# A change to a kernel

A Trainium2 kernel in raw Bass for eight cores. Each change is traced through the code before it is run; then its result is given, and at the end why.

## The inputs

From the reference program:

~~~python
D_MODEL = 1024
BATCH = 2
SEQ = 8192
DEPTH = 1
CHUNK = 64
N_LEFT_CHUNKS = 8
BAND = (N_LEFT_CHUNKS + 1) * CHUNK
MIX_WIDTH = D_MODEL
CONV_WIDTH = MIX_WIDTH // 2
ATTN_WIDTH = MIX_WIDTH - CONV_WIDTH
HEAD_DIM = 64
N_HEADS = ATTN_WIDTH // HEAD_DIM
CONV_KERNEL = 31
MAX_REL = 128
D_FF = 2816
FFN_CONV_KERNEL = 3
IN_COLS = 2 * CONV_WIDTH + 3 * ATTN_WIDTH
EPS = 1e-6
NEG_INF = -1e30
kernel_name = "chunk_causal_conformer_hybrid_block"
def setup_inputs(seed: int = 0) -> dict:
    key = jax.random.key(seed)
    ks = jax.random.split(key, 20)
    L = DEPTH
    nrm = jax.random.normal
    f32 = jnp.float32
    return {
        "x": nrm(ks[0], (BATCH, SEQ, D_MODEL), f32),
        "norm_mix_pre": 1.0 + 0.05 * nrm(ks[1], (L, D_MODEL), f32),
        "w_in": nrm(ks[2], (L, D_MODEL, IN_COLS), f32) * D_MODEL ** -0.5,
        "conv_dw_w": nrm(ks[3], (L, CONV_KERNEL, CONV_WIDTH), f32) * CONV_KERNEL ** -0.5,
        "conv_dw_b": 0.01 * nrm(ks[4], (L, CONV_WIDTH), f32),
        "conv_ln_g": 1.0 + 0.05 * nrm(ks[5], (L, CONV_WIDTH), f32),
        "conv_ln_b": 0.01 * nrm(ks[6], (L, CONV_WIDTH), f32),
        "rel_bias": 0.5 * nrm(ks[7], (L, N_HEADS, 2 * MAX_REL + 1), f32),
        "w_out": nrm(ks[8], (L, MIX_WIDTH, D_MODEL), f32) * MIX_WIDTH ** -0.5,
        "norm_mix_post": 1.0 + 0.05 * nrm(ks[9], (L, D_MODEL), f32),
        "norm_ffn_pre": 1.0 + 0.05 * nrm(ks[10], (L, D_MODEL), f32),
        "w_up": nrm(ks[11], (L, D_MODEL, 2 * D_FF), f32) * D_MODEL ** -0.5,
        "ffn_dw_w": nrm(ks[12], (L, FFN_CONV_KERNEL, 2 * D_FF), f32) * FFN_CONV_KERNEL ** -0.5,
        "ffn_dw_b": 0.01 * nrm(ks[13], (L, 2 * D_FF), f32),
        "w_down": nrm(ks[14], (L, D_FF, D_MODEL), f32) * D_FF ** -0.5,
        "norm_ffn_post": 1.0 + 0.05 * nrm(ks[15], (L, D_MODEL), f32),
    }
~~~

## The kernel

This version passes the check below. Parts that the changes do not touch are left out, as marked.

~~~python
import numpy as np
from contextlib import ExitStack
import concourse.bass as bass
import concourse.mybir as mybir
from concourse.bass_utils import run_bass_kernel_spmd
F32 = mybir.dt.float32
BF16 = mybir.dt.bfloat16
AF = mybir.ActivationFunctionType
ALU = mybir.AluOpType
D = 1024
NT = 21
NQ = 17
QC = NQ * 128
OWN = 2048
DFF = 2816
EPS = 1e-6
NB = 53200
GR = 128
FINE, FINE_END = 9216, 12288
NH = 260
NO = 257
class Sched:
    def __init__(self, nc, es):
        self.nc = nc
        self.es = es
        self.eng = {"pe": nc.tensor, "act": nc.scalar, "dve": nc.vector,
                    "pool": nc.gpsimd, "sp": nc.sync}
        self.sem = {e: es.enter_context(nc.semaphore("s_" + e)) for e in self.eng}
# ... lines 29 to 31 left out
        self.rd = {}
# ... lines 33 to 47 left out
        row = 16384 if name == "ps" else NB * 4
        off = (int(ap.offset) * esz) % row
        free = sorted([(s * esz, n) for s, n in dims[1:] if n > 1 and s != 0], reverse=True)
        runs = []
        def walk(o, d):
            span = sum(s * (n - 1) for s, n in d) + esz
            full = esz
            for s, n in d:
                full *= n
            if not d or full * 2 >= span or span <= 2 * GR:
                runs.append((o, o + span))
                return
            s, n = d[0]
            for i in range(n):
                walk(o + i * s, d[1:])
# ... lines 63 to 74 left out
    def _need(self, e, tok, out):
        if tok is None:
            return
        sem, name, val, peng = tok
        if peng == "pe" and e == "pe":
            return
        if self.known[e].get(name, 0) >= val:
            return
        cur = out.get(name)
        if cur is None or cur[2] < val:
            out[name] = tok
    def _emit_waits(self, e, need):
        kn = self.known[e]
        for name, tok in need.items():
            if kn.get(name, 0) >= tok[2]:
                continue
            self.eng[e].wait_ge(tok[0], tok[2])
            kn[name] = tok[2]
            for n, v in self.snap.get((name, tok[2]), {}).items():
                if kn.get(n, 0) < v:
                    kn[n] = v
# ... lines 96 to 110 left out
    def _record(self, tok, rc, wc):
        for c in rc:
            r = self.rd.get(c)
            if r is None:
                r = self.rd[c] = {}
            cur = r.get(tok[1])
            if cur is None or cur[2] < tok[2]:
                r[tok[1]] = tok
        for c in wc:
            self.wr[c] = tok
            self.rd[c] = {}
    def _cl(self, aps):
        out = []
        for a in aps:
            out += self.cells(a)
        return out
    def op(self, e, fn, reads=(), writes=()):
        rc, wc = self._cl(reads), self._cl(writes)
        self._deps(e, rc, wc)
        ins = fn(self.eng[e])
        self.cnt[e] += 1
        ins.then_inc(self.sem[e], 1)
        tok = (self.sem[e], "s_" + e, self.cnt[e], e)
        self.snap[(tok[1], tok[2])] = dict(self.known[e])
        self._record(tok, rc, wc)
        self.ninst[e] += 1
    def mm(self, fn, reads=(), writes=(), last=True):
        e = "pe"
        rc, wc = self._cl(reads), self._cl(writes)
        self._deps(e, rc, wc)
        ins = fn(self.eng[e])
        self.ninst[e] += 1
        tok = (self.sem[e], "s_pe", self.cnt[e] + 1, e)
        if last:
            self.cnt[e] += 1
            ins.then_inc(self.sem[e], 1)
            self.snap[(tok[1], tok[2])] = dict(self.known[e])
        self._record(tok, rc, wc)
    def dma(self, q, slot, fn, reads=(), writes=()):
        if slot not in self.dsem:
            self.dsem[slot] = [self.es.enter_context(self.nc.semaphore("d_" + slot)), 0]
        rc, wc = self._cl(reads), self._cl(writes)
        self._deps(q, rc, wc, self.dlast.get(slot))
        ins = fn(self.eng[q])
        ds = self.dsem[slot]
        ins.then_inc(ds[0], 16)
        ds[1] += 16
        tok = (ds[0], "d_" + slot, ds[1], None)
        self.dlast[slot] = tok
        self.snap[(tok[1], tok[2])] = dict(self.known[q])
        self._record(tok, rc, wc)
def cat(*lists):
    out = []
    for l in lists:
        out += list(l)
    return out
def build_program():
    nc = bass.Bass("TRN2", target_bir_lowering=False)
    dr = lambda name, shape, dt=F32, kind="ExternalInput": nc.dram_tensor(name, shape, dt, kind=kind).ap()
# ... lines 170 to 184 left out
    h1s = nc.dram_tensor("h1s", [OWN, D], F32).ap()
    scr1 = nc.dram_tensor("scr1", [4, 128, 8, NH], BF16).ap()
    scr2 = nc.dram_tensor("scr2", [4, 8, 128, 288], BF16).ap()
    with ExitStack() as es:
        S = Sched(nc, es)
        big = es.enter_context(nc.sbuf_tensor("big", [128, NB], F32))
        PS = es.enter_context(nc.psum_tensor("ps", [128, 8, 512], F32))
        def view(off, shape, dt):
            n = int(np.prod(shape))
            nb = n * (4 if dt == F32 else 2)
            assert off % 4 == 0 and nb % 4 == 0 and off + nb <= NB * 4, (off, nb)
            ap = big[:, off // 4:(off + nb) // 4]
            if dt != F32:
                ap = ap.bitcast(dt)
            if len(shape) == 2:
                ap = ap.rearrange("p (a b) -> p a b", a=shape[0])
            elif len(shape) == 3:
                ap = ap.rearrange("p (a b c) -> p a b c", a=shape[0], b=shape[1])
            return ap
        ident_f = view(0, [128], F32)
        ident_b = view(512, [128], BF16)
        smat = view(768, [128], BF16)
        gbA = view(1024, [1024], F32)
# ... lines 208 to 211 left out
        nh1 = view(10308, [1], F32)
        rden = view(10312, [8], F32)
        stat = view(10344, [448], F32)
        stat_i = [0]
        def newstat():
            i = stat_i[0]
            stat_i[0] += 1
            assert stat_i[0] <= 448
            return stat[:, i:i + 1]
        E = view(12288, [8, 1024], BF16)
        kT = view(28672, [4, 13 * 128], BF16)
        V1 = view(41984, [13, 8, 65], BF16)
        qT = [view(55552 + i * 4096, [4, 512], BF16) for i in range(2)]
        qh = view(63744, [4, 32], BF16)
        pT_ring = [view(64000 + i * 2048, [2, 512], BF16) for i in range(3)]
        attn_tok = view(70144, [4, 512], BF16)
        T = [view(64000 + i * 10240, [40, 16, 8], BF16) for i in range(2)]
        hin = view(84480, [4, 8, NH], BF16)
        cs = view(74240, [32, NO], BF16)
        attn_outT = view(90752, [4, QC], BF16)
        conv_outT = view(108160, [4, QC], BF16)
        hglu = view(108160, [4, 8, NH], BF16)
        cf = view(108160, [32, NO], F32)
        stage = view(125568, [4, 8, NO], BF16)
        mvr = [view(142080 + i * 1152, [NO], F32) for i in range(2)]
        cb_ring = [view(144384 + i * 1152, [2, NO], BF16) for i in range(3)]
        csq_ring = [view(147840 + i * 1152, [2, NO], BF16) for i in range(3)]
        etmp = [view(143360 + i * 2560, [640], F32) for i in range(3)]
        uT = {2: view(124800, [8, 512], BF16), 1: view(132992, [8, 128], BF16), 0: view(135040, [8, 512], BF16)}
        for i in range(3):
            uT[3 + i] = view(176256 + i * 8192, [8, 512], BF16)
        W_qkv = view(151680, [8, 1536], BF16)
        wsh = view(200832, [160, 8], BF16)
        mexp = view(203392, [16, 8], BF16)
        W_glu = view(12288, [8, 1024], BF16)
        xring = [view(28672 + i * 4096, [1024], F32) for i in range(4)]
# ... lines 248 to 258 left out
        NRING, PF = 8, 6
# ... lines 260 to 266 left out
        w_in_v = w_in_d.rearrange("(k p) c -> p k c", p=128)
        slot_of = lambda w: 12 if w == 0 else (w - 1) % 12
        psb = lambda b: PS[:, b, :]
        psb16 = lambda b: PS[:, b, :].bitcast(BF16)
        ring_i = [0]
        def nbank(n=6):
            i = ring_i[0] % n
            ring_i[0] += 1
            return i
        def rstd_from(ssq, out, n_feat):
            tmp = newstat()
            S.op("pool", lambda e: e.tensor_scalar(out=tmp, in0=ssq, scalar1=1.0 / n_feat, scalar2=EPS, op0=ALU.mult, op1=ALU.add),
                 [ssq], [tmp])
            S.op("pool", lambda e: e.tensor_tensor(out=out, in0=tmp, in1=nh1, op=ALU.pow), [tmp, nh1], [out])
# ... lines 281 to 284 left out
        def x_dma(w):
            i = pos[w] % 4
            S.dma("sp", "xt%d" % i, lambda e: e.dma_start(out=xring[i], in_=xw[w * 128:(w + 1) * 128, :]), [], [xring[i]])
        def s1a(w):
            i = pos[w] % 4
            xt, ub = xring[i], ubr[i]
            ssq, r = newstat(), newstat()
            S.op("act", lambda e: e.activation(out=junk1, in_=xt, func=AF.Square, accum_out=ssq), [xt], [junk1, ssq])
            rstd_from(ssq, r, D)
            S.op("dve", lambda e: e.scalar_tensor_tensor(out=ub, in0=xt, scalar=r, in1=gbA, op0=ALU.mult, op1=ALU.mult),
                 [xt, r, gbA], [ub])
        def s1b(w):
            ub = ubr[pos[w] % 4]
            pt = psb16(6 + pos[w] % 2)
            for k in range(8):
                S.mm(lambda e, k=k: e.transpose(out=pt[:, k * 128:(k + 1) * 128], in_=ub[:, k * 128:(k + 1) * 128], identity=ident_b),
                     [ub[:, k * 128:(k + 1) * 128], ident_b], [pt], last=(k == 7))
        def s1c(w):
            pt = psb16(6 + pos[w] % 2)
            g = grp_of(w)
            j = w - g0_of[g]
            dst = uT[g][:, :, j * 128:(j + 1) * 128]
            S.op("act", lambda e: e.copy(out=dst, in_=pt.rearrange("p (k t) -> p k t", k=8)), [pt], [dst])
        for w in order[:4]:
            x_dma(w)
        S.dma("act", "c_g0", lambda e: e.dma_start(out=gbA, in_=gvec_d[0:1, :].partition_broadcast(128)), [], [gbA])
        S.dma("act", "c_id", lambda e: e.dma_start(out=ident_f, in_=ident_d), [], [ident_f])
        S.op("pool", lambda e: e.memset(nh1, -0.5), [], [nh1])
        for k in range(8):
            S.dma("pool", "wg%d" % k, lambda e, k=k: e.dma_start(out=W_glu[:, k, :], in_=w_in_v[:, k, 0:1024]), [], [W_glu[:, k, :]])
        S.op("dve", lambda e: e.tensor_copy(out=ident_b, in_=ident_f), [ident_f], [ident_b])
        for w in order[:4]:
            s1a(w)
        for w in order[4:8]:
            x_dma(w)
        S.dma("act", "c_flag", lambda e: e.dma_start(out=flag, in_=flag_d), [], [flag])
        S.dma("act", "c_cvt", lambda e: e.dma_start(out=cvt, in_=cvt_d.rearrange("p (a b) -> p a b", a=3)), [], [cvt])
        S.dma("act", "c_fdw", lambda e: e.dma_start(out=fdw, in_=fdw_d.rearrange("p (a b) -> p a b", a=44)), [], [fdw])
        for w in order[:4]:
            s1b(w)
            s1c(w)
        for w in order[4:6]:
            s1a(w)
        nxt = [8, 6, 4, 4]
        def adv_dma():
            if nxt[0] < len(order):
                x_dma(order[nxt[0]])
                nxt[0] += 1
        def adv_a():
            if nxt[1] < len(order):
                s1a(order[nxt[1]])
                nxt[1] += 1
        def hookfn(lim):
            def f():
                if nxt[2] < lim:
                    w = order[nxt[2]]
                    nxt[2] += 1
                    s1b(w)
                    s1c(w)
                    adv_a()
                    adv_dma()
            return f
        def glu(g, hook, first=False):
            lo = 96 if g == 1 else 0
            N = 32 if g == 1 else 512
            n0 = 0 if g == 1 else 4 + 64 * (g - 2)
            nn = N // 8
            rhs = lambda k: uT[g][:, k, lo:lo + N]
            def fin(c, bg, bv):
                sg = sigr[c % 2][:, :N]
                S.op("act", lambda e: e.activation(out=sg, in_=psb(bg)[:, :N], func=AF.Sigmoid), [psb(bg)], [sg])
                dst = hglu[:, c, :, n0:n0 + nn]
                S.op("dve", lambda e: e.tensor_tensor(out=dst.rearrange("p s n -> p n s"), in0=psb(bv)[:, :N].rearrange("p (n s) -> p n s", s=8),
                                                      in1=sg.rearrange("p (n s) -> p n s", s=8), op=ALU.mult), [psb(bv), sg], [dst])
            def blk(col, b, ks):
                for k in ks:
                    S.mm(lambda e, k=k: e.matmul(psb(b)[:, :N], lhsT=W_glu[:, k, col:col + 128], rhs=rhs(k), start=(k == 0), stop=(k == 7)),
                         [W_glu[:, k, col:col + 128], rhs(k)], [psb(b)], last=(k == 7))
            cols = [((4 + c) * 128, c * 128) for c in range(4)]
            if first:
                banks = [nbank() for _ in range(6)]
                for k in range(8):
                    for j in range(6):
                        blk(cols[j // 2][j % 2], banks[j], [k])
                for c in range(3):
                    fin(c, banks[2 * c], banks[2 * c + 1])
                    hook()
                cs_ = [3]
            else:
                cs_ = [0, 1, 2, 3]
            for c in cs_:
                bg, bv = nbank(), nbank()
                blk(cols[c][0], bg, range(8))
                if g != 1:
                    hook()
                blk(cols[c][1], bv, range(8))
                fin(c, bg, bv)
                if c % 2 == 0 or g == 1:
                    hook()
                if g == 5:
                    S.dma("sp", "hst%d" % c, lambda e, c=c: e.dma_start(out=scr1[c], in_=hglu[:, c, :, :]), [hglu[:, c, :, :]], [("scr1", c)])
                    S.dma("sp", "hld%d" % c, lambda e, c=c: e.dma_start(
                        out=hin[:, c, :, :], in_=scr1[c].rearrange("(b c) s n -> (c s) b n", c=16)), [("scr1", c)], [hin[:, c, :, :]])
        def build_T(cc):
            dst = T[cc % 2]
            S.op("dve", lambda e: e.tensor_tensor(out=dst, in0=wsh[:, cc * 40:(cc + 1) * 40, :].unsqueeze(2).to_broadcast([128, 40, 16, 8]),
                                                  in1=mexp.unsqueeze(1).to_broadcast([128, 40, 16, 8]), op=ALU.mult), [wsh, mexp], [dst])
        glu(2, hookfn(9), first=True)
        for k in range(8):
            S.dma("pool", "wq%d" % k, lambda e, k=k: e.dma_start(out=W_qkv[:, k, :], in_=w_in_v[:, k, 1024:2560]), [], [W_qkv[:, k, :]])
        S.dma("pool", "c_wsh", lambda e: e.dma_start(out=wsh, in_=wsh_d.rearrange("p (a b) -> p a b", b=8)), [], [wsh])
        S.dma("pool", "c_mexp", lambda e: e.dma_start(out=mexp, in_=mexp_d.rearrange("p (a b) -> p a b", b=8)), [], [mexp])
        S.dma("pool", "c_smat", lambda e: e.dma_start(out=smat, in_=smat_d), [], [smat])
        glu(1, hookfn(9))
        while nxt[2] < 9:
            hookfn(9)()
        glu(3, hookfn(13))
        while nxt[2] < 13:
            hookfn(13)()
        glu(4, hookfn(17))
        while nxt[2] < 17:
            hookfn(17)()
        build_T(0)
        build_T(1)
        glu(5, hookfn(21))
        while nxt[2] < 21:
            hookfn(21)()
        S.op("pool", lambda e: e.memset(V1[:, :, :, 64:65], 1.0), [], [V1])
        for a, b in ((0, 4), (12, 13)):
            S.op("pool", lambda e, a=a, b=b: e.tensor_scalar(out=V1[:, a:b, :, 64:65], in0=V1[:, a:b, :, 64:65], scalar1=flag, scalar2=1e-30,
                                                             op0=ALU.mult, op1=ALU.max), [V1[:, a:b, :, 64:65], flag], [V1[:, a:b, :, 64:65]])
        def build_E(h):
            et = etmp[h % 3]
            S.dma("sp", "et%d" % (h % 3), lambda e: e.dma_start(out=et, in_=biasT_d[h]), [], [et])
            S.op("act", lambda e: e.activation(out=E[:, h, 0:640], in_=et, func=AF.Exp), [et], [E[:, h, 0:640]])
            S.op("pool", lambda e: e.tensor_copy(out=E[:, h, 640:1024], in_=E[:, h, 0:384]), [E[:, h, 0:384]], [E[:, h, 640:1024]])
        flip = [0, True]
        def evac(dst, src, eng=None):
            if eng is None:
                eng = ("dve", "act")[flip[0] % 2] if flip[1] else "dve"
                flip[0] += 1
            if eng == "act":
                S.op("act", lambda e: e.copy(out=dst, in_=src), [src], [dst])
            else:
                S.op("dve", lambda e: e.tensor_copy(out=dst, in_=src), [src], [dst])
        def proj(g, lo, N, col, bank):
            b = bank()
            for k in range(8):
                S.mm(lambda e, k=k: e.matmul(psb(b)[:, :N], lhsT=W_qkv[:, k, col:col + 128], rhs=uT[g][:, k, lo:lo + N], start=(k == 0), stop=(k == 7)),
                     [W_qkv[:, k, col:col + 128], uT[g][:, k, lo:lo + N]], [psb(b)], last=(k == 7))
            return b
        def qkv(g, bank, eng=None):
            nt = 1 if g == 1 else 4
            N = nt * 128
            w0 = g0_of[g]
            for c in range(4):
                b = proj(g, 0, N, 512 + c * 128, bank)
                if g == 0:
                    evac(kT[:, c, 12 * 128:13 * 128], psb(b)[:, 0:128], eng)
                    evac(kT[:, c, 0:384], psb(b)[:, 128:512], eng)
                else:
                    s = slot_of(w0) * 128
                    evac(kT[:, c, s:s + N], psb(b)[:, :N], eng)
                yield
            if g >= 1:
                for c in range(4):
                    if g == 1:
                        b = proj(g, 96, 32, c * 128, bank)
                        evac(qh[:, c, :], psb(b)[:, :32], eng)
                    else:
                        b = proj(g, 0, 512, c * 128, bank)
                        evac(qT[g % 2][:, c, :], psb(b)[:, :], eng)
                    yield
            if g == 4:
                S.op("pool", lambda e: e.memset(V1[:, 0:4, :, 64:65], 1.0), [], [V1[:, 0:4, :, 64:65]])
            for j in range(nt):
                b = bank()
                for k in range(8):
                    S.mm(lambda e, k=k: e.matmul(psb(b), lhsT=uT[g][:, k, j * 128:(j + 1) * 128], rhs=W_qkv[:, k, 1024:1536], start=(k == 0), stop=(k == 7)),
                         [W_qkv[:, k, 1024:1536], uT[g][:, k, j * 128:(j + 1) * 128]], [psb(b)], last=(k == 7))
                evac(V1[:, slot_of(w0 + j), :, 0:64], psb(b).rearrange("p (h d) -> p h d", h=8), eng)
                yield
        hcount = [0]
        for g in (0, 1, 2):
            for _ in qkv(g, nbank):
                hcount[0] += 1
                if hcount[0] % 3 == 0 and hcount[0] // 3 <= 8:
                    build_E(hcount[0] // 3 - 1)
        def conv_stats(u):
            for j in range(2):
                blk = 2 * u + j
                for bank, src in ((6, cb_ring[u % 3]), (7, csq_ring[u % 3])):
                    S.mm(lambda e, bank=bank, src=src, j=j: e.matmul(psb(bank)[:, :NO], lhsT=smat, rhs=src[:, j, :], start=(blk == 0), stop=(blk == 31)),
                         [smat, src[:, j, :]], [psb(bank)], last=(j == 1))
        for u in range(16):
            cc = u // 4
            if u % 4 == 0 and cc >= 2:
                build_T(cc)
            pr = u % 3
            for j in range(2):
                bl = (2 * u + j) % 8
                for m in range(5):
                    S.mm(lambda e, j=j, bl=bl, m=m: e.matmul(
                        PS[:, 2 * pr + j, (m // 4):NO], lhsT=T[cc % 2][:, bl * 5 + m, :, :].rearrange("p c r -> p (c r)"),
                        rhs=hin[:, cc, bl, (3 - m if m < 4 else 0):(3 - m + NO if m < 4 else NO - 1)], start=(m == 0), stop=(m == 4)),
                         [T[cc % 2][:, bl * 5 + m, :, :], hin[:, cc, bl, :]], [psb(2 * pr + j)], last=(j == 1 and m == 4))
            pp = PS[:, 2 * pr:2 * pr + 2, 0:NO]
            c2 = cf[:, 2 * u:2 * u + 2, :]
            S.op("dve", lambda e: e.tensor_tensor(out=c2, in0=pp, in1=cvt[:, 0, 2 * u:2 * u + 2].unsqueeze(2).to_broadcast([128, 2, NO]), op=ALU.add),
                 [pp, cvt], [c2])
            for j in range(2):
                S.op("act", lambda e, j=j: e.activation(out=csq_ring[u % 3][:, j, :], in_=PS[:, 2 * pr + j, 0:NO], func=AF.Square,
                                                        bias=cvt[:, 0, 2 * u + j:2 * u + j + 1]), [psb(2 * pr + j), cvt], [csq_ring[u % 3][:, j, :]])
            S.op("dve", lambda e: e.tensor_copy(out=cb_ring[u % 3], in_=c2), [c2], [cb_ring[u % 3]])
            if u >= 2:
                conv_stats(u - 2)
        conv_stats(14)
        conv_stats(15)
        mean, var = mvr
        S.op("act", lambda e: e.mul(out=mean, in_=psb(6)[:, :NO], mul=1.0 / 512), [psb(6)], [mean])
        S.op("dve", lambda e: e.tensor_tensor(out=var, in0=mean, in1=mean, op=ALU.mult), [mean], [var])
        S.op("dve", lambda e: e.scalar_tensor_tensor(out=var, in0=psb(7)[:, :NO], scalar=1.0 / 512, in1=var, op0=ALU.mult, op1=ALU.subtract),
             [psb(7), var], [var])
        S.op("dve", lambda e: e.tensor_scalar(out=var, in0=var, scalar1=0.0, scalar2=EPS, op0=ALU.max, op1=ALU.add), [var], [var])
        S.op("act", lambda e: e.activation(out=var, in_=var, func=AF.Ln), [var], [var])
        S.op("act", lambda e: e.activation(out=var, in_=var, func=AF.Exp, scale=-0.5), [var], [var])
        rstdv = var
        def center(q):
            z = cf[:, 4 * q:4 * q + 4, :]
            S.op("pool", lambda e: e.tensor_tensor(out=z, in0=z, in1=mean.unsqueeze(1).to_broadcast([128, 4, NO]), op=ALU.subtract), [z, mean], [z])
        def scale(q):
            z = cf[:, 4 * q:4 * q + 4, :]
            S.op("dve", lambda e: e.tensor_tensor(out=z, in0=z, in1=rstdv.unsqueeze(1).to_broadcast([128, 4, NO]), op=ALU.mult), [z, rstdv], [z])
        def silu(cc):
            for b in range(8 * cc, 8 * cc + 8):
                S.op("act", lambda e, b=b: e.activation(out=cs[:, b, :], in_=cf[:, b, :], func=AF.Silu, scale=cvt[:, 1, b:b + 1], bias=cvt[:, 2, b:b + 1]),
                     [cf[:, b, :], cvt], [cs[:, b, :]])
        def cs_store(cc):
            S.dma("sp", "cst%d" % cc, lambda e: e.dma_start(out=scr2[cc].rearrange("b q n -> q b n")[:, :, 0:NO], in_=cs[:, 8 * cc:8 * cc + 8, :]),
                  [cs[:, 8 * cc:8 * cc + 8, :]], [("scr2", cc)])
        def stage_ld(cc):
            S.dma("sp", "cld%d" % cc, lambda e: e.dma_start(out=stage[:, cc, :, :],
                                                            in_=scr2[cc].rearrange("b (c r) n -> (b c) r n", r=8)[:, :, 0:NO]),
                  [("scr2", cc)], [stage[:, cc, :, :]])
        def reorder(cc, g):
            src = stage[:, cc, :, 1 + 64 * g:65 + 64 * g]
            dst = conv_outT[:, cc, 128 + 512 * g:128 + 512 * (g + 1)]
            S.op("pool", lambda e: e.tensor_copy(out=dst.rearrange("p (n r) -> p r n", r=8), in_=src), [src], [dst])
        def reorder_h():
            S.op("pool", lambda e: e.memset(conv_outT[:, :, 0:126], 0.0), [], [conv_outT[:, :, 0:126]])
            S.op("pool", lambda e: e.tensor_copy(out=conv_outT[:, :, 126:128], in_=stage[:, :, 6:8, 0:1].rearrange("p c r n -> p c (r n)")),
                 [stage[:, :, 6:8, 0:1]], [conv_outT[:, :, 126:128]])
        hooks = {}
        def at(step, f, *a):
            hooks.setdefault(step, []).append(lambda: f(*a))
        for q in range(8):
            at(1 + q, center, q)
            at(4 + q, scale, q)
        SIL = 15
        for cc in range(4):
            at(SIL, silu, cc)
        for cc in range(4):
            at(SIL, cs_store, cc)
            at(SIL + 4 + cc, stage_ld, cc)
        at(SIL + 12, reorder_h)
        for g in range(4):
            for cc in range(4):
                at(SIL + 13 + g * 4 + cc, reorder, cc, g)
        QL = 32
        S.op("pool", lambda e: e.memset(attn_outT[:, :, 0:128 - QL], 0.0), [], [attn_outT[:, :, 0:128 - QL]])
        sp2 = [PS[:, 0:2, :], PS[:, 2:4, :]]
        obank = [psb(6), psb(7)]
        gen_i = [0]
        def gbank():
            gen_i[0] += 1
            return 4 + gen_i[0] % 2
        PACKS = [(4, [(0, 0, 1), (5, 1, 3)]), (3, [(1, 0, 2), (6, 2, 2)]), (2, [(2, 0, 3), (7, 3, 1)]), (1, [(3, 0, 4)]), (0, [(4, 0, 4)])]
        atok = lambda h: attn_tok[:, :, h * 64:(h + 1) * 64]
        for hp in range(4):
            pp = sp2[hp % 2]
            pT = pT_ring[hp % 3]
            for hh in range(2):
                p0 = hh * 64
                for j in range(5):
                    kk = slot_of(4 - j) * 128
                    S.mm(lambda e, hh=hh, p0=p0, j=j, kk=kk: e.matmul(pp[:, hh, j * QL:(j + 1) * QL], lhsT=kT[p0:p0 + 64, hp, kk:kk + 128],
                                                                      rhs=qh[p0:p0 + 64, hp, :], start=(j == 0), stop=(j == 4), skip_group_check=True),
                         [kT[:, hp, kk:kk + 128], qh[:, hp, :]], [pp[:, hh, :]], last=(j == 4 and hh == 1))
            px = pT[:, :, 0:5 * QL]
            S.op("act", lambda e: e.activation(out=px, in_=pp[:, :, 0:5 * QL], func=AF.Exp, scale=0.125), [pp], [px])
            ev = E[:, 2 * hp:2 * hp + 2, 0:640].rearrange("p h (j x) -> p h j x", x=128)[:, :, :, 128 - QL:128]
            px4 = px.rearrange("p h (j x) -> p h j x", x=QL)
            S.op("dve", lambda e: e.tensor_tensor(out=px4, in0=px4, in1=ev, op=ALU.mult), [px, E[:, 2 * hp:2 * hp + 2, 0:640]], [px])
            for hh in range(2):
                h = 2 * hp + hh
                for j in range(5):
                    S.mm(lambda e, hh=hh, h=h, j=j: e.matmul(obank[hh][0:QL, 0:65], lhsT=pT[:, hh, j * QL:(j + 1) * QL], rhs=V1[:, slot_of(4 - j), h, :],
                                                             start=(j == 0), stop=(j == 4), skip_group_check=True),
                         [px, V1[:, slot_of(4 - j), h, :]], [obank[hh]], last=(j == 4))
                rd = rden[0:QL, hh * 4:hh * 4 + 1]
                S.op("dve", lambda e, hh=hh, rd=rd: e.reciprocal(out=rd, in_=obank[hh][0:QL, 64:65]), [obank[hh]], [rden])
                S.op("dve", lambda e, hh=hh, rd=rd, h=h: e.tensor_tensor(out=attn_tok[0:QL, 0, h * 64:(h + 1) * 64], in0=obank[hh][0:QL, 0:64],
                                                                        in1=rd.to_broadcast([QL, 64]), op=ALU.mult),
                     [obank[hh], rden], [attn_tok[:, 0, h * 64:(h + 1) * 64]])
        b = gbank()
        for c in range(4):
            S.mm(lambda e, c=c: e.transpose(out=psb16(b)[:, c * QL:(c + 1) * QL], in_=attn_tok[0:QL, 0, c * 128:(c + 1) * 128],
                                            identity=ident_b[0:QL, 0:QL]), [attn_tok[:, 0, :], ident_b], [psb(b)], last=(c == 3))
        S.op("act", lambda e: e.copy(out=attn_outT[:, :, 128 - QL:128], in_=psb16(b)[:, 0:4 * QL].rearrange("p (c t) -> p c t", c=4)),
             [psb(b)], [attn_outT[:, :, 128 - QL:128]])
        def attention(g, filler, per, s0):
            n0 = g0_of[g]
            steps = [(hp, pk) for hp in range(4) for pk in range(5)]
            def fill(n):
                for _ in range(n):
                    next(filler, None)
            def score(si):
                hp, pk = steps[si]
                e0, segs = PACKS[pk]
                pp = sp2[si % 2]
                for hh in range(2):
                    p0 = hh * 64
                    o_ = 0
                    for x, (j, i0, ni) in enumerate(segs):
                        kk = slot_of(n0 - 4 + j) * 128
                        S.mm(lambda e, hh=hh, p0=p0, kk=kk, o_=o_, i0=i0, ni=ni, x=x: e.matmul(
                            pp[:, hh, o_:o_ + ni * 128], lhsT=kT[p0:p0 + 64, hp, kk:kk + 128], rhs=qT[g % 2][p0:p0 + 64, hp, i0 * 128:(i0 + ni) * 128],
                            start=(x == 0), stop=(x == len(segs) - 1), skip_group_check=True),
                             [kT[:, hp, kk:kk + 128], qT[g % 2][:, hp, i0 * 128:(i0 + ni) * 128]], [pp[:, hh, :]],
                             last=(hh == 1 and x == len(segs) - 1))
                        o_ += ni * 128
            def av(si):
                hp, pk = steps[si]
                e0, segs = PACKS[pk]
                pT = pT_ring[si % 3]
                for hh in range(2):
                    h = 2 * hp + hh
                    x = 0
                    for (j, i0, ni) in segs:
                        for i in range(i0, i0 + ni):
                            S.mm(lambda e, hh=hh, h=h, x=x, i=i, j=j: e.matmul(
                                obank[hh][:, i * 65:i * 65 + 65], lhsT=pT[:, hh, x * 128:(x + 1) * 128], rhs=V1[:, slot_of(n0 - 4 + j), h, :],
                                start=(pk == 0 and x == 0), stop=(pk == 4 and x == 3), skip_group_check=True),
                                 [pT[:, hh, x * 128:(x + 1) * 128], V1[:, slot_of(n0 - 4 + j), h, :]], [obank[hh]], last=(x == 3))
                            x += 1
                if pk == 4:
                    ov = PS[:, 6:8, 0:260].rearrange("p h (n d) -> p h n d", n=4)
                    rd = rden.rearrange("p (h n) -> p h n", h=2).unsqueeze(3)
                    S.op("dve", lambda e: e.reciprocal(out=rd, in_=ov[:, :, :, 64:65]), obank, [rden])
                    dst = attn_tok[:, :, 2 * hp * 64:(2 * hp + 2) * 64]
                    S.op("dve", lambda e: e.tensor_tensor(out=dst.rearrange("p n (h d) -> p h n d", h=2), in0=ov[:, :, :, 0:64],
                                                          in1=rd.to_broadcast([128, 2, 4, 64]), op=ALU.mult), cat(obank, [rden]), [dst])
            score(0)
            score(1)
            for si in range(20):
                hp, pk = steps[si]
                e0, segs = PACKS[pk]
                pp, pT = sp2[si % 2], pT_ring[si % 3]
                S.op("act", lambda e: e.activation(out=pT, in_=pp, func=AF.Exp, scale=0.125), [pp], [pT])
                S.op("dve", lambda e: e.tensor_tensor(out=pT, in0=pT, in1=E[:, 2 * hp:2 * hp + 2, e0 * 128:(e0 + 4) * 128], op=ALU.mult),
                     [pT, E[:, 2 * hp:2 * hp + 2, e0 * 128:(e0 + 4) * 128]], [pT])
                for f in hooks.pop(s0 + si, []):
                    f()
                if si + 2 < 20:
                    score(si + 2)
                flip[1] = not (g == 2 and si == SIL)
                fill(per(si))
                if si >= 1:
                    av(si - 1)
            av(19)
            fill(100)
            for n in range(4):
                b = gbank()
                for c in range(4):
                    S.mm(lambda e, c=c, n=n, b=b: e.transpose(out=psb16(b)[:, c * 128:(c + 1) * 128], in_=attn_tok[:, n, c * 128:(c + 1) * 128],
                                                              identity=ident_b), [attn_tok[:, n, c * 128:(c + 1) * 128], ident_b], [psb(b)], last=(c == 3))
                dst = attn_outT[:, :, (n0 + n - 4) * 128:(n0 + n - 3) * 128]
                S.op("dve", lambda e, b=b: e.tensor_copy(out=dst, in_=psb16(b)[:, 0:512].rearrange("p (c t) -> p c t", c=4)), [psb(b)], [dst])
        def per_a(si):
            return 8 if si == SIL else (1 if si < 4 else 0)
        def per_b(si):
            return 1 if si % 5 != 0 and si < 16 else 0
        attention(2, qkv(3, gbank), per_a, 0)
        attention(3, qkv(4, gbank), per_b, 20)
        attention(4, qkv(5, gbank), per_b, 40)
        w_out_v = w_out_d.rearrange("(k p) c -> p k c", p=128)
        for k in range(8):
            S.dma("pool", "wo%d" % k, lambda e, k=k: e.dma_start(out=W_out[:, k, :], in_=w_out_v[:, k, :]), [], [W_out[:, k, :]])
        S.dma("act", "c_g2", lambda e: e.dma_start(out=gbA, in_=gvec_d[2:3, :].partition_broadcast(128)), [], [gbA])
        S.dma("act", "c_g1", lambda e: e.dma_start(out=gbB, in_=gvec_d[1:2, :].partition_broadcast(128)), [], [gbB])
        attention(5, iter(()), lambda si: 0, 60)
        assert not hooks
        S.op("pool", lambda e: e.memset(u2T[:, :, 2050:2052], 0.0), [], [u2T[:, :, 2050:2052]])
        w_up_v = w_up_d.rearrange("(k p) c -> p k c", p=128)
        w_down_v = w_down_d.rearrange("(f p) c -> p f c", p=128)
        seq = [(H, j, iv) for H in range(2) for j in range(22) for iv in range(2)]
        def load_wup(si):
            H, j, iv = seq[si]
            cbk = (22 + j) if iv else j
            sl = si % NRING
            S.dma("pool", "wup%d" % sl, lambda e: e.dma_start(out=wring[sl], in_=w_up_v[:, :, cbk * 128:(cbk + 1) * 128]), [], [wring[sl]])
        pair = lambda i: 2 * ((i + 1) % 3)
        def a4_s0(i):
            w = i + 4
            xt = xt4[i % 3]
            S.dma("sp", "xu%d" % (i % 3), lambda e: e.dma_start(out=xt, in_=xw[w * 128:(w + 1) * 128, :]), [], [xt])
            for half in range(2):
                bk = pair(i) + half
                for k in range(8):
                    src = (conv_outT if k < 4 else attn_outT)[:, k % 4, i * 128:(i + 1) * 128]
                    S.mm(lambda e, k=k, half=half, src=src, bk=bk: e.matmul(psb(bk), lhsT=src, rhs=W_out[:, k, half * 512:(half + 1) * 512],
                                                                            start=(k == 0), stop=(k == 7)),
                         [src, W_out[:, k, half * 512:(half + 1) * 512]], [psb(bk)], last=(k == 7))
        def a4_s1(i):
            pp = PS[:, pair(i):pair(i) + 2, :]
            xt, h1 = xt4[i % 3], h1r4[i % 4]
            ssq, r = newstat(), newstat()
            S.op("act", lambda e: e.activation(out=junk4.rearrange("p (a b) -> p a b", a=2), in_=pp, func=AF.Square, accum_out=ssq), [pp], [junk4, ssq])
            rstd_from(ssq, r, D)
            for half in range(2):
                hs = slice(half * 512, (half + 1) * 512)
                S.op("dve", lambda e, half=half, hs=hs: e.scalar_tensor_tensor(out=h1[:, hs], in0=pp[:, half, :], scalar=r, in1=gbB[:, hs],
                                                                               op0=ALU.mult, op1=ALU.mult), [psb(pair(i) + half), r, gbB[:, hs]], [h1[:, hs]])
            S.op("dve", lambda e: e.tensor_tensor(out=h1, in0=h1, in1=xt, op=ALU.add), [h1, xt], [h1])
        def a4_s2(i):
            h1, ub = h1r4[i % 4], ub4[i % 2]
            if i >= 1:
                S.dma("sp", "h1w%d" % (i % 4), lambda e: e.dma_start(out=h1s[(i - 1) * 128:i * 128, :], in_=h1), [h1], [("h1s", i - 1)])
            ssq, r = newstat(), newstat()
            S.op("act", lambda e: e.activation(out=junk4, in_=h1, func=AF.Square, accum_out=ssq), [h1], [junk4, ssq])
            rstd_from(ssq, r, D)
            S.op("dve", lambda e: e.scalar_tensor_tensor(out=ub, in0=h1, scalar=r, in1=gbA, op0=ALU.mult, op1=ALU.mult), [h1, r, gbA], [ub])
        def a4_s2b(i):
            ub = ub4[i % 2]
            pt = psb16(6 + i % 2)
            for k in range(8):
                S.mm(lambda e, k=k: e.transpose(out=pt[:, k * 128:(k + 1) * 128], in_=ub[:, k * 128:(k + 1) * 128], identity=ident_b),
                     [ub, ident_b], [pt], last=(k == 7))
        def a4_s3(i):
            pt = psb16(6 + i % 2)
            ptv = pt.rearrange("p (k t) -> p k t", k=8)
            if i >= 1:
                dst = u2T[:, :, 2 + (i - 1) * 128:2 + i * 128]
                S.op("act", lambda e: e.copy(out=dst, in_=ptv), [pt], [dst])
            else:
                S.op("act", lambda e: e.activation(out=u2T[:, :, 0:2], in_=ptv[:, :, 126:128], func=AF.Identity, scale=flag), [pt, flag], [u2T[:, :, 0:2]])
        def a4_iter(t):
            if 0 <= t - 5 < NQ:
                a4_s3(t - 5)
            if 0 <= t - 4 < NQ:
                a4_s2b(t - 4)
            if 0 <= t - 3 < NQ:
                a4_s2(t - 3)
            if 0 <= t - 1 < NQ:
                a4_s1(t - 1)
            if t < NQ:
                a4_s0(t)
# ... lines 742 to 747 left out
        PU = [PS[:, 3 * i:3 * i + 3, :] for i in range(2)]
        PD = PS[:, 6:8, :]
# ... lines 750 to 833 left out
_CACHE = {}
# ... lines 835 to 843 left out
    c16, s, cc, b, m, r = np.ogrid[0:16, 0:8, 0:4, 0:8, 0:5, 0:8]
# ... lines 845 to 847 left out
    wsh = np.ascontiguousarray(np.where(ok, w[np.clip(30 - d, 0, 30), ch], f32(0.0)), dtype=f32).reshape(128, 1280)
    q = np.arange(128)
    mexp = (q[:, None] // 8 == q[None, :] // 8).astype(f32)
# ... lines 851 to 891 left out
~~~

## The check

Each version is built for the chip and then run in the instruction-level simulator with its race detector on. The run must end, and the outputs must be finite and agree with the reference within bounds. A version can fail by a data race, a semaphore race, a deadlock, NaN or inf, wrong values, a read of memory that it has not written, or a refusal by the build. The simulator fills memory that was never written with NaN and refuses most reads of bytes that still belong to an earlier tile.

## Change 1, to the kernel above

~~~diff
--- before.py
+++ after.py
@@ -225,7 +225,7 @@
         qh = view(63744, [4, 32], BF16)
         pT_ring = [view(64000 + i * 2048, [2, 512], BF16) for i in range(3)]
         attn_tok = view(70144, [4, 512], BF16)
-        T = [view(64000 + i * 10240, [40, 16, 8], BF16) for i in range(2)]
+        T = [view(64000 + i * 5120, [20, 16, 8], BF16) for i in range(4)]
         hin = view(84480, [4, 8, NH], BF16)
         cs = view(74240, [32, NO], BF16)
         attn_outT = view(90752, [4, QC], BF16)
@@ -325,7 +325,7 @@
             s1c(w)
         for w in order[4:6]:
             s1a(w)
-        nxt = [8, 6, 4, 4]
+        nxt = [8, 6, 4, 0]
         def adv_dma():
             if nxt[0] < len(order):
                 x_dma(order[nxt[0]])
@@ -343,6 +343,10 @@
                     s1c(w)
                     adv_a()
                     adv_dma()
+                    if nxt[3] < 8:
+                        k = nxt[3]
+                        nxt[3] += 1
+                        S.dma("pool", "wq%d" % k, lambda e: e.dma_start(out=W_qkv[:, k, :], in_=w_in_v[:, k, 1024:2560]), [], [W_qkv[:, k, :]])
             return f
         def glu(g, hook, first=False):
             lo = 96 if g == 1 else 0
@@ -386,12 +390,10 @@
                     S.dma("sp", "hld%d" % c, lambda e, c=c: e.dma_start(
                         out=hin[:, c, :, :], in_=scr1[c].rearrange("(b c) s n -> (c s) b n", c=16)), [("scr1", c)], [hin[:, c, :, :]])
         def build_T(cc):
-            dst = T[cc % 2]
-            S.op("dve", lambda e: e.tensor_tensor(out=dst, in0=wsh[:, cc * 40:(cc + 1) * 40, :].unsqueeze(2).to_broadcast([128, 40, 16, 8]),
-                                                  in1=mexp.unsqueeze(1).to_broadcast([128, 40, 16, 8]), op=ALU.mult), [wsh, mexp], [dst])
+            dst = T[cc % 4]
+            S.op("dve", lambda e: e.tensor_tensor(out=dst, in0=wsh[:, cc * 20:(cc + 1) * 20, :].unsqueeze(2).to_broadcast([128, 20, 16, 8]),
+                                                  in1=mexp.unsqueeze(1).to_broadcast([128, 20, 16, 8]), op=ALU.mult), [wsh, mexp], [dst])
         glu(2, hookfn(9), first=True)
-        for k in range(8):
-            S.dma("pool", "wq%d" % k, lambda e, k=k: e.dma_start(out=W_qkv[:, k, :], in_=w_in_v[:, k, 1024:2560]), [], [W_qkv[:, k, :]])
         S.dma("pool", "c_wsh", lambda e: e.dma_start(out=wsh, in_=wsh_d.rearrange("p (a b) -> p a b", b=8)), [], [wsh])
         S.dma("pool", "c_mexp", lambda e: e.dma_start(out=mexp, in_=mexp_d.rearrange("p (a b) -> p a b", b=8)), [], [mexp])
         S.dma("pool", "c_smat", lambda e: e.dma_start(out=smat, in_=smat_d), [], [smat])
@@ -404,8 +406,8 @@
         glu(4, hookfn(17))
         while nxt[2] < 17:
             hookfn(17)()
-        build_T(0)
-        build_T(1)
+        for q in range(4):
+            build_T(q)
         glu(5, hookfn(21))
         while nxt[2] < 21:
             hookfn(21)()
@@ -418,15 +420,25 @@
             S.dma("sp", "et%d" % (h % 3), lambda e: e.dma_start(out=et, in_=biasT_d[h]), [], [et])
             S.op("act", lambda e: e.activation(out=E[:, h, 0:640], in_=et, func=AF.Exp), [et], [E[:, h, 0:640]])
             S.op("pool", lambda e: e.tensor_copy(out=E[:, h, 640:1024], in_=E[:, h, 0:384]), [E[:, h, 0:384]], [E[:, h, 640:1024]])
-        flip = [0, True]
+        flip = [0, True, False]
+        pend = []
+        gen_i = [0]
         def evac(dst, src, eng=None):
             if eng is None:
                 eng = ("dve", "act")[flip[0] % 2] if flip[1] else "dve"
                 flip[0] += 1
-            if eng == "act":
-                S.op("act", lambda e: e.copy(out=dst, in_=src), [src], [dst])
+            def go():
+                if eng == "act":
+                    S.op("act", lambda e: e.copy(out=dst, in_=src), [src], [dst])
+                else:
+                    S.op("dve", lambda e: e.tensor_copy(out=dst, in_=src), [src], [dst])
+            if flip[2]:
+                pend.append((4 + gen_i[0] % 2, go))
             else:
-                S.op("dve", lambda e: e.tensor_copy(out=dst, in_=src), [src], [dst])
+                go()
+        def flush():
+            while pend:
+                pend.pop(0)[1]()
         def proj(g, lo, N, col, bank):
             b = bank()
             for k in range(8):
@@ -478,16 +490,15 @@
                          [smat, src[:, j, :]], [psb(bank)], last=(j == 1))
         for u in range(16):
             cc = u // 4
-            if u % 4 == 0 and cc >= 2:
-                build_T(cc)
             pr = u % 3
             for j in range(2):
                 bl = (2 * u + j) % 8
+                bt = (2 * u + j) % 4
                 for m in range(5):
-                    S.mm(lambda e, j=j, bl=bl, m=m: e.matmul(
-                        PS[:, 2 * pr + j, (m // 4):NO], lhsT=T[cc % 2][:, bl * 5 + m, :, :].rearrange("p c r -> p (c r)"),
+                    S.mm(lambda e, j=j, bl=bl, bt=bt, m=m: e.matmul(
+                        PS[:, 2 * pr + j, (m // 4):NO], lhsT=T[u // 2 % 4][:, bt * 5 + m, :, :].rearrange("p c r -> p (c r)"),
                         rhs=hin[:, cc, bl, (3 - m if m < 4 else 0):(3 - m + NO if m < 4 else NO - 1)], start=(m == 0), stop=(m == 4)),
-                         [T[cc % 2][:, bl * 5 + m, :, :], hin[:, cc, bl, :]], [psb(2 * pr + j)], last=(j == 1 and m == 4))
+                         [T[u // 2 % 4][:, bt * 5 + m, :, :], hin[:, cc, bl, :]], [psb(2 * pr + j)], last=(j == 1 and m == 4))
             pp = PS[:, 2 * pr:2 * pr + 2, 0:NO]
             c2 = cf[:, 2 * u:2 * u + 2, :]
             S.op("dve", lambda e: e.tensor_tensor(out=c2, in0=pp, in1=cvt[:, 0, 2 * u:2 * u + 2].unsqueeze(2).to_broadcast([128, 2, NO]), op=ALU.add),
@@ -496,6 +507,8 @@
                 S.op("act", lambda e, j=j: e.activation(out=csq_ring[u % 3][:, j, :], in_=PS[:, 2 * pr + j, 0:NO], func=AF.Square,
                                                         bias=cvt[:, 0, 2 * u + j:2 * u + j + 1]), [psb(2 * pr + j), cvt], [csq_ring[u % 3][:, j, :]])
             S.op("dve", lambda e: e.tensor_copy(out=cb_ring[u % 3], in_=c2), [c2], [cb_ring[u % 3]])
+            if u % 2 == 1 and u // 2 + 4 < 8:
+                build_T(u // 2 + 4)
             if u >= 2:
                 conv_stats(u - 2)
         conv_stats(14)
@@ -540,7 +553,7 @@
         for q in range(8):
             at(1 + q, center, q)
             at(4 + q, scale, q)
-        SIL = 15
+        SIL = 18
         for cc in range(4):
             at(SIL, silu, cc)
         for cc in range(4):
@@ -554,44 +567,60 @@
         S.op("pool", lambda e: e.memset(attn_outT[:, :, 0:128 - QL], 0.0), [], [attn_outT[:, :, 0:128 - QL]])
         sp2 = [PS[:, 0:2, :], PS[:, 2:4, :]]
         obank = [psb(6), psb(7)]
-        gen_i = [0]
         def gbank():
             gen_i[0] += 1
-            return 4 + gen_i[0] % 2
+            b = 4 + gen_i[0] % 2
+            while any(x[0] == b for x in pend):
+                pend.pop(0)[1]()
+            return b
         PACKS = [(4, [(0, 0, 1), (5, 1, 3)]), (3, [(1, 0, 2), (6, 2, 2)]), (2, [(2, 0, 3), (7, 3, 1)]), (1, [(3, 0, 4)]), (0, [(4, 0, 4)])]
         atok = lambda h: attn_tok[:, :, h * 64:(h + 1) * 64]
-        for hp in range(4):
-            pp = sp2[hp % 2]
-            pT = pT_ring[hp % 3]
+        htok = view(203648, [512], BF16)
+        def halo_score(hp):
+            gbank(), gbank()
+            px = pT_h[hp % 2]
             for hh in range(2):
                 p0 = hh * 64
                 for j in range(5):
                     kk = slot_of(4 - j) * 128
-                    S.mm(lambda e, hh=hh, p0=p0, j=j, kk=kk: e.matmul(pp[:, hh, j * QL:(j + 1) * QL], lhsT=kT[p0:p0 + 64, hp, kk:kk + 128],
-                                                                      rhs=qh[p0:p0 + 64, hp, :], start=(j == 0), stop=(j == 4), skip_group_check=True),
-                         [kT[:, hp, kk:kk + 128], qh[:, hp, :]], [pp[:, hh, :]], last=(j == 4 and hh == 1))
-            px = pT[:, :, 0:5 * QL]
-            S.op("act", lambda e: e.activation(out=px, in_=pp[:, :, 0:5 * QL], func=AF.Exp, scale=0.125), [pp], [px])
+                    S.mm(lambda e, hh=hh, p0=p0, j=j, kk=kk: e.matmul(
+                        psb(4 + hh)[:, j * QL:(j + 1) * QL], lhsT=kT[p0:p0 + 64, hp, kk:kk + 128], rhs=qh[p0:p0 + 64, hp, :],
+                        start=(j == 0), stop=(j == 4), skip_group_check=True),
+                         [kT[:, hp, kk:kk + 128], qh[:, hp, :]], [psb(4 + hh)], last=(j == 4))
+            ph = PS[:, 4:6, 0:5 * QL]
+            S.op("act", lambda e: e.activation(out=px.rearrange("p (h x) -> p h x", h=2), in_=ph, func=AF.Exp, scale=0.125), [psb(4), psb(5)], [px])
+            px4 = px.rearrange("p (h j x) -> p h j x", h=2, x=QL)
             ev = E[:, 2 * hp:2 * hp + 2, 0:640].rearrange("p h (j x) -> p h j x", x=128)[:, :, :, 128 - QL:128]
-            px4 = px.rearrange("p h (j x) -> p h j x", x=QL)
             S.op("dve", lambda e: e.tensor_tensor(out=px4, in0=px4, in1=ev, op=ALU.mult), [px, E[:, 2 * hp:2 * hp + 2, 0:640]], [px])
+        def halo_av(hp):
+            b = gbank()
+            px = pT_h[hp % 2]
             for hh in range(2):
                 h = 2 * hp + hh
                 for j in range(5):
-                    S.mm(lambda e, hh=hh, h=h, j=j: e.matmul(obank[hh][0:QL, 0:65], lhsT=pT[:, hh, j * QL:(j + 1) * QL], rhs=V1[:, slot_of(4 - j), h, :],
-                                                             start=(j == 0), stop=(j == 4), skip_group_check=True),
-                         [px, V1[:, slot_of(4 - j), h, :]], [obank[hh]], last=(j == 4))
-                rd = rden[0:QL, hh * 4:hh * 4 + 1]
-                S.op("dve", lambda e, hh=hh, rd=rd: e.reciprocal(out=rd, in_=obank[hh][0:QL, 64:65]), [obank[hh]], [rden])
-                S.op("dve", lambda e, hh=hh, rd=rd, h=h: e.tensor_tensor(out=attn_tok[0:QL, 0, h * 64:(h + 1) * 64], in0=obank[hh][0:QL, 0:64],
-                                                                        in1=rd.to_broadcast([QL, 64]), op=ALU.mult),
-                     [obank[hh], rden], [attn_tok[:, 0, h * 64:(h + 1) * 64]])
-        b = gbank()
-        for c in range(4):
-            S.mm(lambda e, c=c: e.transpose(out=psb16(b)[:, c * QL:(c + 1) * QL], in_=attn_tok[0:QL, 0, c * 128:(c + 1) * 128],
-                                            identity=ident_b[0:QL, 0:QL]), [attn_tok[:, 0, :], ident_b], [psb(b)], last=(c == 3))
-        S.op("act", lambda e: e.copy(out=attn_outT[:, :, 128 - QL:128], in_=psb16(b)[:, 0:4 * QL].rearrange("p (c t) -> p c t", c=4)),
-             [psb(b)], [attn_outT[:, :, 128 - QL:128]])
+                    S.mm(lambda e, hh=hh, h=h, j=j, b=b: e.matmul(
+                        psb(b)[0:QL, hh * 65:hh * 65 + 65], lhsT=px[:, (hh * 5 + j) * QL:(hh * 5 + j + 1) * QL], rhs=V1[:, slot_of(4 - j), h, :],
+                        start=(hh == 0 and j == 0), stop=(hh == 1 and j == 4), skip_group_check=True),
+                         [px, V1[:, slot_of(4 - j), h, :]], [psb(b)], last=(j == 4 and hh == 1))
+            ov = psb(b)[0:QL, 0:130].rearrange("p (h d) -> p h d", h=2)
+            rd = rdh[0:QL, :]
+            S.op("dve", lambda e: e.reciprocal(out=rd.unsqueeze(2), in_=ov[:, :, 64:65]), [psb(b)], [rd])
+            dst = htok[0:QL, 2 * hp * 64:(2 * hp + 2) * 64]
+            S.op("dve", lambda e: e.tensor_tensor(out=dst.rearrange("p (h d) -> p h d", h=2), in0=ov[:, :, 0:64],
+                                                  in1=rd.unsqueeze(2).to_broadcast([QL, 2, 64]), op=ALU.mult), [psb(b), rd], [dst])
+        def halo_out():
+            b = gbank()
+            for c in range(4):
+                S.mm(lambda e, c=c: e.transpose(out=psb16(b)[:, c * QL:(c + 1) * QL], in_=htok[0:QL, c * 128:(c + 1) * 128],
+                                                identity=ident_b[0:QL, 0:QL]), [htok, ident_b], [psb(b)], last=(c == 3))
+            dst = attn_outT[:, :, 128 - QL:128]
+            S.op("dve", lambda e: e.tensor_copy(out=dst, in_=psb16(b)[:, 0:4 * QL].rearrange("p (c t) -> p c t", c=4)), [psb(b)], [dst])
+        pT_h = [view(204672 + i * 640, [10 * QL], BF16) for i in range(2)]
+        rdh = view(12256, [2], F32)
+        for hp in range(4):
+            at(3 + 2 * hp, halo_score, hp)
+            at(4 + 2 * hp, halo_av, hp)
+        at(13, halo_out)
         def attention(g, filler, per, s0):
             n0 = g0_of[g]
             steps = [(hp, pk) for hp in range(4) for pk in range(5)]
@@ -647,10 +676,14 @@
                     f()
                 if si + 2 < 20:
                     score(si + 2)
+                flush()
                 flip[1] = not (g == 2 and si == SIL)
+                flip[2] = True
                 fill(per(si))
+                flip[2] = False
                 if si >= 1:
                     av(si - 1)
+            flush()
             av(19)
             fill(100)
             for n in range(4):
~~~

### Trace

1. The hunks in order.
- `T` becomes four views of [20,16,8] bf16, 5120 B each, 64000 to 84480.
- `nxt[3]` starts at 0.
- `hookfn` issues one `W_qkv[:, k, :]` DMA (slot `wq%d`) per effective hook.
- `build_T` takes 20 rows of `wsh` into `T[cc % 4]`; the old `wq` loop goes.
- `build_T(0..3)` before `glu(5)`.
- `evac` may defer into `pend`, tagged `4 + gen_i[0] % 2`; new `flush`.
- The conv loop reads `T[u // 2 % 4]` at `bt * 5 + m`.
- `build_T(u // 2 + 4)` after odd `u`.
- `SIL` 15 to 18.
- `gbank` drains `pend`; halo attention becomes hooks at steps 3 to 10 and 13, on banks 4 and 5, with new `htok`, `pT_h`, `rdh`.
- `attention` flushes before `fill` and after the loop.

2. `_deps`, parts of `cells`, the views on lines 208 to 211 and 248 to 266 (`junk1`, `sigr`, `ubr`, `W_out`) and `order` are left out. `op`, `mm` and `dma` compute waits from declared reads and writes in trace order, so the questions are trace order and declarations.

3. Are all eight `wq` DMAs issued before use? Effective hooks run `nxt[2]` from 4 to 21, 17 calls, so k = 0..7 go on the first eight, ending in `glu(3)`. The lambda runs at once inside `S.dma`, so `k` is current. The first reader is `proj`, after `glu(5)`. `W_qkv` spans 151680 to 151680 + 24576 = 176256, where `uT[3]` starts. The first DMA now comes in `glu(2)`, only five hooks earlier than before; any left-out view in that range is not visible. Each DMA declares its write.

4. Do the `T` indices name the same `wsh` rows? Old row: 40·cc + 5·bl + m = 5·blk + m, with blk = 2u + j. New: q = u // 2 holds rows 20q to 20q + 19, and the offset is 5·(blk % 4) + m. For u = 0, j = 1: row 5 + m. For u = 5, j = 1: blk 11, q = 2, bt = 3, row 55 + m. For u = 15, j = 1: q = 7, bt = 3, row 155 + m, at most 159. The rows agree.

5. Is a `T` slot rebuilt too early? `build_T(4)` into `T[0]` is traced after u = 1, the last user of q = 0. Likewise 5, 6, 7 follow u = 3, 5, 7 into `T[1..3]`, first read at u = 10, 12, 14 (q = 4 at u = 8). The matmul reads declare `T[u // 2 % 4][...]`, and their token is `cnt + 1`, raised by the `last=(j == 1 and m == 4)` matmul of the same u. `wsh` and `mexp` are loaded after `glu(2)`, before `build_T(0)`.

6. Deferred evacuation. In `qkv(3..5)` each `next` does `bank()`, eight matmuls, one `evac`, `yield`. The tag equals the bank just returned. At `si == SIL` with eight fills: proj A on bank 5 is pending, proj B on 4 is pending, and proj C asks for 5, so `gbank` pops A before its matmuls are traced. A pending copy at a hook: `halo_score` calls `gbank(), gbank()`, covering both banks. In g = 2, `per_a` fills only at si 0 to 3 and 18; the si = 3 fill stays pending into step 4, where `halo_av(0)` takes one bank. If it is the pending bank it is drained; otherwise the other bank is free, and `flush()` follows in the same step.

7. Does deferral let a reader precede its writer? During attention(g) the filler writes `qT[(g+1) % 2]` and later slots. For g = 2: `qkv(3)` writes kT and V1 slots 8 to 11 (w0 = 9, assuming groups 0-3, 4, 5-8, 9-12 from `qkv`'s layout), while attention(2) reads windows 1 to 8, slots 0 to 7. The final `flush()` and an undeferred `fill(100)` come before attention(g+1) traces `score(0)`. In g = 3, `per_b` gives 12 fills (si 1-4, 6-9, 11-14); `qkv(4)` writes kT slots 0 to 3 while attention(3) reads slots 4 to 11. A later write only moves further from old readers.

8. Does the moved halo read live data? It reads kT and V1 at `slot_of(4..0)` = 3, 2, 1, 0, 12. Slots 0 to 3 are overwritten by `qkv(4)` from step 22; the halo ends at step 13. The `g == 4` memset also comes later. `qh` (63744 to 64000) is written in `qkv(1)` and lies below `pT_ring`. `E` is complete before the conv loop: 8 + 9 + 12 = 29 yields, at least 24.

9. New buffers. `mexp` ends at 203392 + 256 = 203648. `htok` spans 203648 to 204672; `pT_h` ends at 204672 + 1280 = 205952, below 212800. `rdh` spans 12256 to 12264; `stat` ends at 10344 + 1792 = 12136 and `E` starts at 12288. `px` is written whole (320 = 2·160) by the activation before the multiply. `htok[0:32]` gets 128 columns per hp, all four by step 10, before `halo_out`. `pT_h[0]` is read at step 4 and rewritten at step 7.

10. PSUM in the halo. Scores: the row tiles p0 = 0 and 64 write banks 4 and 5, different banks, as the Trainium skill's page "PSUM — Partial Sum Buffer" requires. `start=(j == 0)` clears each bank, and the later j write disjoint columns. In `halo_av` two groups share a bank with `start` only on the first matmul; hh = 1 finds columns 65 to 129 clear, overwrites, then accumulates, which that page lists as a working idiom. The DVE ops have one PSUM input each: `ov` with `rd` in SBUF, both on partitions 0 to 31. `rd.unsqueeze(2)` is [32,2,1], matching `ov[:, :, 64:65]`. Each reader declares the whole bank `psb(b)`. The transposes write even bf16 runs of 32, and the copy is [128,4,32] on both sides.

11. `SIL = 18`. `silu` writes `cs` (74240 to 90688) at step 18, after `scale(7)` at step 11. `stage_ld` runs at 22 to 25 into 125568 to 142016, overlapping `uT[0..2]`, which are dead after `qkv(2)`. `reorder_h` is at 30, `reorder` at 31 to 46, all below 80, so `assert not hooks` holds. `conv_outT` overwrites `cf` only after `silu`. `etmp` and `mvr` are unaffected. At si = 18 eight fills finish `qkv(3)` (4 + 8 = 12); `score(19)` was traced at si = 17 and reads `qT[0]`, not `qT[1]`. `attn_outT` columns 96 to 127 are written at step 13, the memset covers 0 to 95, and `a4_s0` reads both much later.

12. Removed block. The old halo used `sp2`, `obank`, `pT_ring`, `attn_tok`. Attention's first writes now meet the conv's last accesses directly: `score(0)` declares `pp[:, hh, :]`, `av(0)` declares `obank[hh]`, whose readers (`mean`, `var`) declared `psb(6)` and `psb(7)`, and the Exp declares `pT` over the `T` bytes. These waits come from their own declarations.

13. No fault was found in the printed lines. The riskiest new access is a matmul into bank 4 or 5 while a deferred copy still needs it; `while any(x[0] == b for x in pend)` in `gbank` closes it. The remaining risk is an overlap of `htok`, `pT_h`, `rdh` or the earlier `W_qkv` load with left-out views. The version is expected to pass.

Verdict before the run: it passes the check (chance of passing: 77 in 100).

### Result

The version passed the check. It also gave the right result on a Trainium2 chip.

## Why change 1 passed

A near version failed with a data race:

~~~text
PsumBankConflict: PSUM bank conflict (core 0): PE WRITE(ps) and the earlier PE WRITE(ps) both use PSUM bank 4, partitions 0-31, and nothing orders them: the earlier instruction is PE instruction #1005 and engine PE is only synchronized with PE instructions through #974. PSUM collision: two Tensor Engine matmuls from different row tiles (stationary operands at SBUF partitions 0 and 64, tiling mode 64x128) write the same PSUM bank quadrant (partitions 0-127 and 0-127) without ordering. The PE array runs different row tiles of one tiling mode concurrently; on trn2 this is NRT error 1004 (PSUM_COLLISION) at 4 or more fp32 columns per matmul and silently wrong sums at 1-2 columns.
[cut]
~~~

From that version to this one:

~~~diff
--- before.py
+++ after.py
@@ -578,5 +578,5 @@
         htok = view(203648, [512], BF16)
         def halo_score(hp):
-            b = gbank()
+            gbank(), gbank()
             px = pT_h[hp % 2]
             for hh in range(2):
@@ -584,9 +584,10 @@
                 for j in range(5):
                     kk = slot_of(4 - j) * 128
-                    S.mm(lambda e, hh=hh, p0=p0, j=j, kk=kk, b=b: e.matmul(
-                        psb(b)[:, hh * 5 * QL + j * QL:hh * 5 * QL + (j + 1) * QL], lhsT=kT[p0:p0 + 64, hp, kk:kk + 128], rhs=qh[p0:p0 + 64, hp, :],
-                        start=(hh == 0 and j == 0), stop=(hh == 1 and j == 4), skip_group_check=True),
-                         [kT[:, hp, kk:kk + 128], qh[:, hp, :]], [psb(b)], last=(j == 4 and hh == 1))
-            S.op("act", lambda e: e.activation(out=px, in_=psb(b)[:, 0:10 * QL], func=AF.Exp, scale=0.125), [psb(b)], [px])
+                    S.mm(lambda e, hh=hh, p0=p0, j=j, kk=kk: e.matmul(
+                        psb(4 + hh)[:, j * QL:(j + 1) * QL], lhsT=kT[p0:p0 + 64, hp, kk:kk + 128], rhs=qh[p0:p0 + 64, hp, :],
+                        start=(j == 0), stop=(j == 4), skip_group_check=True),
+                         [kT[:, hp, kk:kk + 128], qh[:, hp, :]], [psb(4 + hh)], last=(j == 4))
+            ph = PS[:, 4:6, 0:5 * QL]
+            S.op("act", lambda e: e.activation(out=px.rearrange("p (h x) -> p h x", h=2), in_=ph, func=AF.Exp, scale=0.125), [psb(4), psb(5)], [px])
             px4 = px.rearrange("p (h j x) -> p h j x", h=2, x=QL)
             ev = E[:, 2 * hp:2 * hp + 2, 0:640].rearrange("p h (j x) -> p h j x", x=128)[:, :, :, 128 - QL:128]
~~~

The most fragile place is the rewritten `halo_score`. Its two heads take `kT[p0:p0 + 64, ...]` with `p0 = hh * 64`, so they are different row tiles of the PE array. The Trainium skill's page "PSUM — Partial Sum Buffer" states that different row tiles may not write one bank at the same time and that software must order them. `Sched` adds no such order: `_need` returns at once when `peng == "pe" and e == "pe"`. Only the bank choice protects the pair.

This version writes `psb(4 + hh)[:, j * QL:(j + 1) * QL]`, head 0 into bank 4 and head 1 into bank 5. The line `gbank(), gbank()` first drains deferred copies from both banks. The original kernel was protected the same way, by `pp[:, hh, ...]` of the two-bank `sp2`.

The near version took one `b = gbank()` and packed both heads into `psb(b)` at `hh * 5 * QL + j * QL`, 320 columns. Its message names two PE writes to bank 4 from stationary operands at partitions 0 and 64, tiling mode 64x128, which matches those matmuls; message and page agree. `halo_av` shares one bank safely: its `lhsT=px[:, ...]` spans all 128 partitions for both heads, and `start` is set once.

The trace in hindsight. Step 10 decided it: row tiles 0 and 64 write banks 4 and 5. Step 6 covered the drain by `gbank(), gbank()`.

Step 3 is wrong in "only five hooks earlier": `glu(2)` makes four hook calls and the first `wq` DMA is issued in the first of them, so it comes three hooks earlier than the old loop. Step 6 has the banks swapped at `si == SIL`: 17 `gbank` calls come before (4 fills, 8 in `halo_score`, 4 in `halo_av`, 1 in `halo_out`), so proj A takes bank 4, B takes bank 5 and C asks for 4. Neither slip changes the argument; in step 6 `gbank` drains whichever bank it returns.

Steps 3 and 9 rested on left-out views, and step 7 guessed the groups in `g0_of`. The passing run settles those doubts for `htok`, `pT_h`, `rdh` and the earlier `W_qkv` load: the outputs agree with the reference, and the chip run gave the right result.

To carry over. When a change gives new PSUM destinations to matmuls of one tiling mode whose stationary operands start at different partitions (0 and 64 here), check that different row tiles do not write the same bank quadrant without a wait or an explicit drain between them, since issue order on TensorE does not keep row tiles apart.
